# A change to a kernel

A Trainium2 kernel in Tile for eight cores. Each change is traced through the code before it is run; then its result is given, and at the end why.

## The inputs

From the reference program:

~~~python
D_MODEL = 1024
BATCH = 1
SEQ = 1024
DEPTH = 2
N_MIXERS = 2
EPS = 1e-6
A_EXPAND = 2
A_WIDTH = A_EXPAND * D_MODEL
A_CHUNK = 128
A_HEADS = 16
A_HEAD_DIM = A_WIDTH // A_HEADS
B_GROUPS = ((128, 1), (512, 4), (2048, 16))
B_N_GROUPS = len(B_GROUPS)
B_HEADS = 16
B_HEAD_DIM = 64
B_WIDTH = B_HEADS * B_HEAD_DIM
B_QKV = B_N_GROUPS * 3 * B_WIDTH
B_TOTAL_HEADS = B_N_GROUPS * B_HEADS
REL_BUCKETS = 32
REL_EXACT = 8
REL_MAX_DISTANCE = 1024
N_A_LAYERS = (DEPTH + 1) // 2
N_B_LAYERS = DEPTH // 2
NEG_INF = -1e30
kernel_name = "hybrid_gmlp_dilated_attn_encoder"
_drawn_inputs = setup_float32
def setup_float32(seed: int = 0) -> dict:
    key = jax.random.key(0)
    ks = jax.random.split(key, 16)
    f32 = jnp.float32
    x = jax.random.normal(ks[0], (BATCH, SEQ, D_MODEL), f32)
    norm_pre = 1.0 + 0.1 * jax.random.normal(ks[1], (DEPTH, D_MODEL), f32)
    norm_post = 1.0 + 0.1 * jax.random.normal(ks[2], (DEPTH, D_MODEL), f32)
    a_w_in = jax.random.normal(ks[3], (N_A_LAYERS, D_MODEL, 3 * A_WIDTH), f32) * D_MODEL ** -0.5
    a_w_s = jax.random.normal(ks[4], (N_A_LAYERS, A_HEADS, A_CHUNK, A_CHUNK), f32) * A_CHUNK ** -0.5
    a_b_s = 1.0 + 0.1 * jax.random.normal(ks[5], (N_A_LAYERS, A_HEADS, A_CHUNK), f32)
    a_vnorm_g = 1.0 + 0.1 * jax.random.normal(ks[6], (N_A_LAYERS, A_WIDTH), f32)
    a_vnorm_b = 0.1 * jax.random.normal(ks[7], (N_A_LAYERS, A_WIDTH), f32)
    a_w_out = jax.random.normal(ks[8], (N_A_LAYERS, A_WIDTH, D_MODEL), f32) * A_WIDTH ** -0.5
    b_w_in = jax.random.normal(ks[9], (N_B_LAYERS, D_MODEL, B_QKV + B_WIDTH), f32) * D_MODEL ** -0.5
    b_w_out = jax.random.normal(ks[10], (N_B_LAYERS, B_WIDTH, D_MODEL), f32) * B_WIDTH ** -0.5
    rel_bias = 0.5 * jax.random.normal(ks[11], (REL_BUCKETS, B_TOTAL_HEADS), f32)
    return {"x": x, "norm_pre": norm_pre, "norm_post": norm_post,
            "a_w_in": a_w_in, "a_w_s": a_w_s, "a_b_s": a_b_s,
            "a_vnorm_g": a_vnorm_g, "a_vnorm_b": a_vnorm_b, "a_w_out": a_w_out,
            "b_w_in": b_w_in, "b_w_out": b_w_out, "rel_bias": rel_bias}
def setup_float32(seed=0):
    import zlib
    import numpy as np
    out = dict(_drawn_inputs(seed))
    spreads = {}
    factors = {}
    for name, (base, spread) in spreads.items():
        noise = np.random.default_rng([zlib.crc32(name.encode()), seed]).standard_normal(out[name].shape)
        drawn = base * np.exp(spread * noise) if base else spread * noise
        out[name] = __import__('jax').numpy.asarray(drawn.astype(out[name].dtype))
    for name, factor in factors.items():
        out[name] = (out[name] * factor).astype(out[name].dtype)
    return out
def setup_inputs():
    return {k: jnp.asarray(v).astype(jnp.bfloat16) for k, v in setup_float32(0).items()}
~~~

## The kernel

This version passes the check below.

~~~python
import math
from contextlib import ExitStack
import numpy as np
import ml_dtypes
from concourse import mybir
import concourse.bass as bass
from concourse.masks import make_identity
G = [list(range(8))]
ACT = mybir.ActivationFunctionType
ALU = mybir.AluOpType
BF = mybir.dt.bfloat16
F32 = mybir.dt.float32
EPS = 1e-6
L = 384
DILS = (1, 4, 16)
M8 = ("core_a", "core_b", "hbm")
def input_shard_spec():
    return {"x": (None, M8, None), "a_w_s": (None, M8, None, None), "a_b_s": (None, M8, None),
            "a_vnorm_g": (None, M8), "a_vnorm_b": (None, M8)}
def bucket(rel):
    rel = np.asarray(rel, dtype=np.int64)
    ret = np.where(rel > 0, 16, 0)
    n = np.abs(rel)
    nf = np.maximum(n, 1).astype(np.float32)
    large = 8 + (np.log(nf / np.float32(8)) / np.float32(math.log(1024 / 8)) * np.float32(8)).astype(np.int32)
    large = np.minimum(large, 15)
    return ret + np.where(n < 8, n, large)
def onehots():
    oh = np.zeros((33, 3, 2, L), np.float32)
    x = np.arange(L)
    for g, dil in enumerate(DILS):
        for kind in range(2):
            rel = (x - 191) if kind == 0 else (191 - x)
            if g == 2:
                ok = (np.abs(rel) <= 128) & (rel % 2 == 0)
                b = bucket(rel * 8)
            else:
                ok = np.abs(rel) <= 64
                b = bucket(rel * dil)
            for i in range(L):
                oh[b[i] if ok[i] else 32, g, kind, i] = 1.0
    return oh.reshape(33, 3 * 2 * L).astype(ml_dtypes.bfloat16)
def kernel(tc, ins, outs):
    nc = tc.nc
    x = ins["x"][0]
    out = outs[0][0]
    aw = ins["a_w_in"][0].rearrange("(k p) c -> p k c", p=128)
    awo = ins["a_w_out"][0].rearrange("(k p) c -> p k c", p=128)
    bw = ins["b_w_in"][0].rearrange("(k p) c -> p k c", p=128)
    bwo = ins["b_w_out"][0].rearrange("(k p) c -> p k c", p=128)
    oh_d = nc.inline_tensor(onehots(), "relonehot")
    line_d = nc.dram_tensor("biasline", [2, 6, L], BF)
    with ExitStack() as es:
        es.enter_context(nc.allow_non_contiguous_dma(reason="small parameter loads"))
        es.enter_context(nc.allow_low_precision(reason="bf16 operands"))
        es.enter_context(tc.manual_schedule())
        P = es.enter_context(tc.sbuf_pool(name="const", bufs=1))
        Actx = ExitStack()
        A = Actx.enter_context(tc.sbuf_pool(name="apool", bufs=1))
        W = Actx.enter_context(tc.sbuf_pool(name="work", bufs=2))
        def T(shape, dt, name):
            return P.tile(shape, dt, name=name)
        def TA(shape, dt, name):
            return A.tile(shape, dt, name=name)
        xo = T([128, 1024], BF, "xo")
        nc.scalar.dma_start(out=xo[:], in_=x)
        eps = T([128, 1], F32, "eps")
        nc.vector.memset(eps[:], EPS)
        dmy = T([128, 1], F32, "dmy")
        def table(fn):
            nc.scalar.activation(dmy[:], eps[:], fn)
        table(ACT.Abs_reciprocal_sqrt)
        pid = nc.sync.partition_id()
        wA = [TA([128, 8, 256], BF, f"wA{i}") for i in range(3)]
        nc.sync.dma_start(out=wA[0][:], in_=aw[:, :, bass.ds(pid * 256 + 2048, 256)])
        tab = T([33, 3, 2], BF, "tab")
        nc.vector.memset(tab[:], -1e30)
        vb2 = TA([2, 256], BF, "vb2")
        nc.vector.memset(vb2[:], 1.0)
        g0T = T([128, 8], BF, "g0T")
        g1T = T([128, 8], BF, "g1T")
        nc.sync.dma_start(out=g0T[:], in_=ins["norm_pre"][0].rearrange("(k p) -> p k", p=128))
        oh = TA([33, 3, 2, L], BF, "oh")
        nc.sync.dma_start(out=oh[:], in_=oh_d[:, :].rearrange("b (g k x) -> b g k x", g=3, k=2))
        nc.sync.dma_start(out=tab[0:32], in_=ins["rel_bias"].rearrange("b (g h) -> b g h", g=3)[:, :, bass.ds(pid * 2, 2)])
        ws = TA([128, 2, 128], BF, "ws")
        nc.sync.dma_start(out=ws[:], in_=ins["a_w_s"][0].rearrange("h p q -> p h q"))
        bs2 = TA([2, 2, 128], BF, "bs2")
        nc.sync.dma_start(out=bs2[1:2], in_=ins["a_b_s"][0].unsqueeze(0))
        nc.sync.dma_start(out=vb2[0:1], in_=ins["a_vnorm_b"][:, :])
        ident = T([128, 128], BF, "ident")
        make_identity(nc, ident[:])
        flip = T([128, 128], BF, "flip")
        nc.gpsimd.memset(flip[:], 0.0)
        nc.gpsimd.affine_select(out=flip[:], in_=flip[:], compare_op=ALU.not_equal, fill=1.0, base=-127,
                                pattern=[[1, 128]], channel_multiplier=1)
        ones_bf = T([128, 1], BF, "ones_bf")
        nc.vector.memset(ones_bf[:], 1.0)
        mhalf = T([128, 8], F32, "mhalf")
        nc.vector.memset(mhalf[:], -0.5)
        junk = T([128, 1024], BF, "junk")
        junk2 = T([128, 512], BF, "junk2")
        ps = es.enter_context(tc.psum_pool(name="ps", bufs=4))
        def bank(shape, dt, tag="bk"):
            return ps.tile(shape, dt, name=tag)
        def rstd_of(dst, parts, name):
            b0 = T([128, 1], F32, name)
            nc.vector.tensor_scalar(b0[:], parts[0], 1.0 / 1024, EPS, op0=ALU.mult, op1=ALU.add)
            nc.scalar.activation(dst, parts[1], ACT.Abs_reciprocal_sqrt, scale=1.0 / 1024, bias=b0[:])
        def to_hT(src, r, gT, hs, hr, name):
            h = T([128, 1024], BF, "h_" + name)
            for c in range(2):
                nc.vector.tensor_scalar(h[:, 512 * c:512 * c + 512], src[:, 512 * c:512 * c + 512], r, None, op0=ALU.mult)
            ph = [bank([128, 4, 128], BF), bank([128, 4, 128], BF)]
            for k in range(8):
                nc.tensor.transpose(ph[k // 4][:, k % 4], h[:, k * 128:(k + 1) * 128], ident[:])
            for i in range(4):
                nc.vector.tensor_tensor(hs[i][:], ph[i // 2][:, 2 * (i % 2):2 * (i % 2) + 2],
                                        gT[:, 2 * i:2 * i + 2].unsqueeze(2).to_broadcast([128, 2, 128]), op=ALU.mult)
            with tc.collective(replica_groups=G, shared_outs=[t[:] for t in hr], sems=4) as cc:
                for i in range(4):
                    inc = cc.remote_dma_broadcast_einops(hr[i][:], hs[i][:], remote_sem=cc.sems[i], repeat="R p k f -> S p k R f")
                for i in range(4):
                    cc.wait_inc(cc.sems[i], inc, acquire=[hr[i][:]])
        def hTv(hr, k, hf):
            return hr[k // 2][:, k % 2, 4 * hf:4 * hf + 4, :].rearrange("p r f -> p (r f)")
        qM = [[T([128, 1024], BF, f"qM{g}{h}") for h in range(2)] for g in range(3)]
        kM = [[T([128, 1024], BF, f"kM{g}{h}") for h in range(2)] for g in range(3)]
        vt = T([128, 3, 8, 192], BF, "vt")
        mxb = T([128, 24, 65], BF, "mxb")
        oth = [slice(64, 128), slice(0, 64)]
        for g in range(3):
            for h in range(2):
                nc.gpsimd.memset(kM[g][h][oth[h]], 1.0)
        nc.gpsimd.memset(vt[:].rearrange("p g b x -> p (g b) x")[:, :, 64:128], 1.0)
        sso = T([128, 2], F32, "sso")
        ro = T([128, 1], F32, "ro")
        nc.scalar.activation(junk[:, 0:512], xo[:, 0:512], ACT.Square, accum_out=sso[:, 0:1])
        nc.vector.tensor_tensor_reduce(junk2[:], xo[:, 512:1024], xo[:, 512:1024], 1.0, 0.0, op0=ALU.mult, op1=ALU.add,
                                       accum_out=sso[:, 1:2])
        rstd_of(ro[:], (sso[:, 1:2], sso[:, 0:1]), "b0x")
        hs0 = [T([128, 2, 128], BF, f"hs0_{i}") for i in range(4)]
        hrA = [T([128, 2, 8, 128], BF, f"hr{i}") for i in range(4)]
        to_hT(xo[:], ro[:], g0T, hs0, hrA, "a")
        table(ACT.Gelu_apprx_tanh)
        def gate(dst, src):
            nc.vector.tensor_copy(dst, src)
        gate(wA[1][0:1, 0, 0:1], hs0[3][0:1, 0, 0:1])
        nc.sync.dma_start(out=wA[1][:], in_=aw[:, :, bass.ds(pid * 256, 256)])
        nc.sync.dma_start(out=wA[2][:], in_=aw[:, :, bass.ds(pid * 256 + 4096, 256)])
        wsT = TA([128, 2, 128], BF, "wsT")
        pw = bank([128, 2, 128], BF)
        for h in range(2):
            nc.tensor.transpose(pw[:, h], ws[:, h], ident[:])
        nc.vector.tensor_copy(wsT[:], pw[:])
        pr = bank([1, 256], F32)
        nc.tensor.matmul(pr[:], ones_bf[:], wsT[:].rearrange("p h q -> p (h q)"), start=True, stop=True)
        nc.vector.tensor_copy(bs2[0:1].rearrange("p h q -> p (h q)"), pr[:])
        Rb = TA([128, 2, 128], BF, "Rb")
        pR = bank([128, 2, 128], F32)
        for h in range(2):
            nc.tensor.matmul(pR[:, h], vb2[:, h * 128:(h + 1) * 128], bs2[:, h], start=True, stop=True)
        nc.vector.tensor_copy(Rb[:], pR[:])
        lsb = TA([2, 3, 2, L], BF, "lsb")
        for g in range(3):
            for kind in range(2):
                pb = bank([2, L], F32)
                nc.tensor.matmul(pb[:], tab[:, g, :], oh[:, g, kind, :], start=True, stop=True)
                nc.scalar.copy(lsb[:, g, kind, :], pb[:])
        nc.sync.dma_start(out=g1T[:], in_=ins["norm_pre"][1].rearrange("(k p) -> p k", p=128))
        for kind in range(2):
            nc.sync.dma_start(out=line_d[kind].rearrange("(g h) x -> h g x", g=3), in_=lsb[:, :, kind, :])
        Bn = T([128, 2, 4, 256], BF, "Bn")
        B2 = T([128, 2, 2, 128], BF, "B2")
        lh = line_d[:, :, :].tensor
        for kind in range(2):
            for gh in range(4):
                nc.sync.dma_start(out=Bn[:, kind, gh, :], in_=bass.AP(lh, (kind * 6 + gh) * L, [[1, 128], [1, 256]]))
            nc.sync.dma_start(out=B2[:, kind], in_=bass.AP(lh, (kind * 6 + 4) * L + 64, [[1, 128], [L, 2], [1, 128]]))
        for g in range(3):
            for h in range(2):
                nc.vector.memset(qM[g][h][oth[h]], 0.0)
        nc.vector.memset(mxb[:], 0.0)
        woA = [T([128, 2, 1024], BF, f"woA{i}") for i in range(8)]
        wB = [T([128, 8, 128], BF, f"wB{j}") for j in range(10)]
        Gb = T([128, 256], BF, "Gb")
        Gp = [T([128, 1024], BF, f"Gp{i}") for i in range(2)]
        order = [0, 1, 3, 4, 6, 7, 9, 2, 5, 8]
        def load_wB(js):
            for j in js:
                nc.sync.dma_start(out=wB[j][:], in_=bw[:, :, bass.ds(pid * 128 + j * 1024, 128)])
        nc.sync.dma_start(out=Gb[:], in_=ins["a_vnorm_g"][0].partition_broadcast(128))
        for i in range(2):
            nc.sync.dma_start(out=woA[i][:], in_=awo[:, 2 * i:2 * i + 2])
        vg = [TA([128, 2, 256], BF, f"vg{t}") for t in range(4)]
        stt = TA([128, 8, 6], F32, "stt")
        sta = TA([128, 8, 8, 6], F32, "sta")
        pv = [bank([128, 2, 256], F32, "o") for _ in range(4)]
        for k in range(8):
            for t in range(8):
                nc.tensor.matmul(pv[t // 2][:, t % 2], hrA[k // 2][:, k % 2, t], wA[0][:, k], start=(k == 0 and t % 2 == 0),
                                 stop=(k == 7), skip_group_check=True)
        for t2 in range(4):
            nc.scalar.activation(vg[t2][:], pv[t2][:], ACT.Gelu_apprx_tanh)
            for i in range(2):
                nc.vector.bn_stats(stt[:, 2 * t2 + i, :], vg[t2][:, i])
        with tc.collective(replica_groups=G, shared_outs=[sta[:]], sems=1) as cc:
            inc = cc.remote_dma_broadcast_einops(sta[:].rearrange("p r t s -> p r (t s)"), stt[:].rearrange("p t s -> p (t s)"),
                                                 remote_sem=cc.sems[0], repeat="R p f -> S p R f")
            cc.wait_inc(cc.sems[0], inc, acquire=[sta[:]])
        gate2 = nc.gpsimd.tensor_copy
        gate2(woA[2][0:1, 0, 0:1], sta[0:1, 0, 0, 0:1])
        for i in range(2, 8):
            nc.sync.dma_start(out=woA[i][:], in_=awo[:, 2 * i:2 * i + 2])
        nc.sync.dma_start(out=Gp[0][:], in_=ins["norm_post"][0].partition_broadcast(128))
        load_wB(order[0:1])
        ug = [[TA([128, 4, 128], BF, f"ug{h}{hf}") for hf in range(2)] for h in range(2)]
        def proj_ug(h, hf, mid=None):
            pp = []
            for wi in (1, 2):
                p = bank([128, 512], F32, "o")
                for k in range(8):
                    nc.tensor.matmul(p[:], wA[wi][:, k, 128 * h:128 * h + 128], hTv(hrA, k, hf), start=(k == 0), stop=(k == 7))
                pp.append(p)
            u = W.tile([128, 512], BF, name="u")
            th = W.tile([128, 512], BF, name="th")
            tu = W.tile([128, 512], BF, name="tu")
            nc.scalar.activation(u[:], pp[0][:], ACT.Gelu_apprx_tanh)
            nc.scalar.activation(th[:], pp[1][:], ACT.Tanh, scale=0.5)
            if mid is not None:
                mid()
            nc.vector.scalar_tensor_tensor(tu[:], th[:], 1.0, u[:], op0=ALU.add, op1=ALU.mult)
            nc.vector.scalar_tensor_tensor(ug[h][hf][:].rearrange("p t f -> p (t f)"), pp[1][:], 0.5, tu[:], op0=ALU.mult, op1=ALU.mult)
        mv = TA([128, 8, 2], F32, "mv")
        rstd = T([128, 8], F32, "rstd")
        vn = [TA([128, 4, 256], BF, f"vn{i}") for i in range(2)]
        vc = [TA([128, 4, 256], BF, f"vc{i}") for i in range(2)]
        def ln_stats():
            for t in range(8):
                nc.vector.bn_aggr(mv[:, t, :], sta[:, :, t, :])
            nc.gpsimd.tensor_scalar(rstd[:], mv[:, :, 1], 1.0, EPS, op0=ALU.mult, op1=ALU.add)
            nc.gpsimd.tensor_tensor(rstd[:], rstd[:], mhalf[:], op=ALU.pow)
        def ln_apply():
            for t in range(8):
                nc.vector.tensor_scalar(vn[t // 4][:, t % 4], vg[t // 2][:, t % 2], mv[:, t, 0:1], rstd[:, t:t + 1],
                                        op0=ALU.subtract, op1=ALU.mult)
                if t % 4 == 3:
                    nc.vector.tensor_tensor(vc[t // 4][:], vn[t // 4][:], Gb[:].unsqueeze(1).to_broadcast([128, 4, 256]), op=ALU.mult)
        ys = [TA([128, 8, 128], BF, f"ys{h}") for h in range(2)]
        yr = [TA([128, 8, 128], BF, f"yr{h}") for h in range(2)]
        def spatial(h):
            for t4 in range(2):
                pg = bank([128, 4, 128], F32)
                nc.tensor.matmul(pg[:], ident[:], Rb[:, h].unsqueeze(1).to_broadcast([128, 4, 128]), start=True, stop=False,
                                 skip_group_check=True)
                for t in range(4):
                    nc.tensor.matmul(pg[:, t], vc[t4][:, t, 128 * h:128 * h + 128], wsT[:, h], start=False, stop=True,
                                     skip_group_check=True)
                nc.vector.tensor_tensor(ys[h][:, 4 * t4:4 * t4 + 4], pg[:], ug[h][t4][:], op=ALU.mult)
        def send_y(h):
            with tc.collective(replica_groups=G, shared_outs=[yr[h][:]], sems=1) as cc:
                inc = cc.remote_dma_broadcast_einops(yr[h][:], ys[h][:], remote_sem=cc.sems[0], rearrange="R p S f -> S p R f")
                cc.wait_inc(cc.sems[0], inc, acquire=[yr[h][:]])
        proj_ug(0, 0, ln_stats)
        ln_apply()
        proj_ug(0, 1)
        proj_ug(1, 0)
        spatial(0)
        send_y(0)
        gate2(wB[order[1]][0:1, 0, 0:1], yr[0][0:1, 0, 0:1])
        load_wB(order[1:3])
        BnN = T([128, 4, 256], BF, "BnN")
        B2N = T([128, 2, 128], BF, "B2N")
        for c in range(2):
            pf = bank([128, 2, 256], F32)
            nc.tensor.matmul(pf[:], flip[:], Bn[:, 0, 2 * c:2 * c + 2], start=True, stop=True)
            nc.scalar.copy(BnN[:, 2 * c:2 * c + 2], pf[:])
        pf = bank([128, 2, 128], F32)
        nc.tensor.matmul(pf[:], flip[:], B2[:, 0], start=True, stop=True)
        nc.scalar.copy(B2N[:], pf[:])
        proj_ug(1, 1)
        spatial(1)
        send_y(1)
        gate2(wB[order[3]][0:1, 0, 0:1], yr[1][0:1, 0, 0:1])
        load_wB(order[3:])
        table(ACT.Abs_reciprocal_sqrt)
        def post(po, i, res, dst, name, finish_r):
            s2 = T([128, 2], F32, "s2" + name)
            rr = T([128, 1], F32, "rr" + name)
            t1 = T([128, 1024], F32, "t1")
            b0 = T([128, 1], F32, "b0" + name)
            for c in range(2):
                cs = slice(c * 512, c * 512 + 512)
                nc.scalar.activation(junk[:, cs], po[c][:], ACT.Square, accum_out=s2[:, c:c + 1])
                nc.vector.tensor_tensor(t1[:, cs], po[c][:], Gp[i][:, cs], op=ALU.mult)
                if c == 0:
                    nc.vector.tensor_scalar(b0[:], s2[:, 0:1], 1.0 / 1024, EPS, op0=ALU.mult, op1=ALU.add)
            finish_r(rr[:], s2[:, 1:2], b0)
            for c in range(2):
                cs = slice(c * 512, c * 512 + 512)
                nc.vector.scalar_tensor_tensor(dst[:, cs], t1[:, cs], rr[:], res[:, cs], op0=ALU.mult, op1=ALU.add)
        def r_table(dst, part, b0):
            nc.scalar.activation(dst, part, ACT.Abs_reciprocal_sqrt, scale=1.0 / 1024, bias=b0[:])
        def r_lnexp(dst, part, b0):
            nc.scalar.activation(dst, part, ACT.Ln, scale=1.0 / 1024, bias=b0[:])
            nc.scalar.activation(dst, dst, ACT.Exp, scale=-0.5)
        x1 = T([128, 1024], BF, "x1")
        po = [bank([128, 512], F32) for c in range(2)]
        for h in range(2):
            for c in range(2):
                for R in range(8):
                    nc.tensor.matmul(po[c][:], yr[h][:, R], woA[R][:, h, c * 512:(c + 1) * 512],
                                     start=(h == 0 and R == 0), stop=(h == 1 and R == 7))
        post(po, 0, xo, x1, "a", r_table)
        ss = T([128, 2], F32, "ss")
        r2 = T([128, 1], F32, "r2")
        for c in range(2):
            nc.scalar.activation(junk[:, 512 * c:512 * c + 512], x1[:, 512 * c:512 * c + 512], ACT.Square, accum_out=ss[:, c:c + 1])
        rstd_of(r2[:], (ss[:, 0:1], ss[:, 1:2]), "b0h")
        hs1 = [T([128, 2, 128], BF, f"hs1_{i}") for i in range(4)]
        hrB = [T([128, 2, 8, 128], BF, f"hr{i}") for i in range(4)]
        to_hT(x1[:], r2[:], g1T, hs1, hrB, "b")
        table(ACT.Exp)
        woB = [T([128, 2, 1024], BF, f"woA{i}") for i in range(4)]
        gate2(woB[0][0:1, 0, 0:1], hrB[3][0:1, 0, 0, 0:1])
        for i in range(4):
            nc.sync.dma_start(out=woB[i][:], in_=bwo[:, 2 * i:2 * i + 2])
        nc.sync.dma_start(out=Gp[1][:], in_=ins["norm_post"][1].partition_broadcast(128))
        Actx.close()
        W = es.enter_context(tc.tile_pool(name="work2", bufs=3, reuse_waits="tile"))
        sg = T([128, 1024], BF, "sg")
        mx = T([128, 24, 2], F32, "mx")
        nM = T([65, 1024], BF, "nM")
        ybs = T([128, 8, 128], BF, "ybs")
        ybr = T([128, 8, 128], BF, "ybr")
        own = [slice(0, 64), slice(64, 128)]
        def blocks(g):
            res = []
            for b in range(8):
                if g == 0:
                    lo, hi, base = 0, 1024, 128 * b
                elif g == 1:
                    lo, hi, base = 256 * (b // 2), 256 * (b // 2) + 256, 128 * b
                else:
                    res.append((128 * b, 128 * b, 128, 0))
                    continue
                s = max(lo, base - 64)
                e = min(hi, base + 192)
                res.append((base, s, e - s, s - (base - 64)))
            return res
        def grp(ap, g, hf):
            if g == 0:
                return ap[:, 512 * hf:512 * hf + 512]
            if g == 1:
                return ap.rearrange("p (r i) -> p i r", r=4)[:, 128 * hf:128 * hf + 128, :]
            return ap.rearrange("p (c a) -> p a c", c=8)[:, 64 * hf:64 * hf + 64, :]
        def tokview(ap, g):
            if g == 0:
                return ap
            if g == 1:
                return ap.rearrange("p (i r) -> p i r", r=4)
            return ap.rearrange("p (a c) -> p a c", c=8)
        def ordered(ap, g):
            if g == 0:
                return ap
            if g == 1:
                return ap.rearrange("p (i r) -> p r i", r=4)
            return ap.rearrange("p (a c) -> p c a", c=8)
        def bias(kind, g, h):
            if g < 2:
                return BnN[:, 2 * g + h] if kind == 0 else Bn[:, 1, 2 * g + h]
            return B2N[:, h] if kind == 0 else B2[:, 1, h]
        def evac_qk(p, g, which, hf):
            dst = (qM if which == 0 else kM)[g]
            for h in range(2):
                d = grp(dst[h][own[h]], g, hf)
                s = tokview(p[own[h]], g)
                sc = 0.125 if which == 0 else 1.0
                nc.scalar.activation(d, s, ACT.Copy, scale=sc)
        def proj_qk(g, which, fill):
            for hf in range(2):
                p = bank([128, 512], F32, "o")
                for k in range(8):
                    nc.tensor.matmul(p[:], wB[3 * g + which][:, k], hTv(hrB, k, hf), start=(k == 0), stop=(k == 7))
                evac_qk(p, g, which, hf)
                for f in fill[2 * hf:2 * hf + 2]:
                    f()
        def pass1(g):
            bl = blocks(g)
            per = 4 if g == 2 else 2
            st = 512 // per
            def unit(h, b):
                pS = bank([128, 512], F32)
                for i in range(per):
                    q0, k0, n, j0 = bl[b + i]
                    nc.tensor.matmul(pS[:, i * st:i * st + n], qM[g][h][:, q0:q0 + 128], kM[g][h][:, k0:k0 + n], start=True, stop=True)
                for i in range(per):
                    q0, k0, n, j0 = bl[b + i]
                    jk = W.tile([128, 256], BF, name="jk")
                    nc.vector.tensor_tensor_reduce(jk[:, 0:n], pS[:, i * st:i * st + n], bias(0, g, h)[:, j0:j0 + n], 1.0, -3e38,
                                                   op0=ALU.add, op1=ALU.max, accum_out=mx[:, g * 8 + b + i, 1 - h:2 - h])
                if h == 1 and b + per == 8:
                    nc.vector.tensor_copy(mxb[:, g * 8:g * 8 + 8, 0:65:64], mx[:, g * 8:g * 8 + 8])
            return [lambda h=h, b=b: unit(h, b) for h in range(2) for b in range(0, 8, per)]
        def proj_gate(fill):
            for hf in range(2):
                p = bank([128, 512], F32, "o")
                for k in range(8):
                    nc.tensor.matmul(p[:], wB[9][:, k], hTv(hrB, k, hf), start=(k == 0), stop=(k == 7))
                th = W.tile([128, 512], BF, name="th")
                nc.scalar.activation(th[:], p[:], ACT.Tanh, scale=0.5)
                t2 = W.tile([128, 512], BF, name="tu")
                nc.vector.tensor_scalar(t2[:], th[:], 0.5, 0.5, op0=ALU.mult, op1=ALU.add)
                nc.vector.tensor_tensor(sg[:, 512 * hf:512 * hf + 512], t2[:], p[:], op=ALU.mult)
                for f in fill[2 * hf:2 * hf + 2]:
                    f()
        def proj_v(g, b4):
            p = bank([128, 4, 2, 64], F32, "o")
            for i in range(4):
                b = b4 * 4 + i
                for k in range(8):
                    hh = hrB[k // 2][:, k % 2].rearrange("p r f -> p (r f)")
                    if g == 0:
                        lt = hh[:, 128 * b:128 * b + 128]
                    elif g == 1:
                        lt = hh.rearrange("p (i r) -> p r i", r=4)[:, b // 2, 128 * (b % 2):128 * (b % 2) + 128]
                    else:
                        lt = hh.rearrange("p (a c) -> p c a", c=8)[:, b]
                    nc.tensor.matmul(p[:, i], lt, wB[3 * g + 2][:, k], start=(k == 0), stop=(k == 7))
            d = vt[:, g, 4 * b4:4 * b4 + 4].rearrange("p k (s x) -> p k s x", x=64)[:, :, 0::2, :]
            nc.vector.tensor_copy(d, p[:])
        def maxima():
            for hf in range(2):
                R = [bank([65, 512], F32) for g in range(3)]
                for g in range(3):
                    for b in range(8):
                        rhs = ident[:]
                        if g == 0:
                            if b // 4 != hf:
                                continue
                            o = R[g][:, 128 * (b % 4):128 * (b % 4) + 128]
                        elif g == 1:
                            if b % 2 != hf:
                                continue
                            o = ordered(R[g][:], 1)[:, b // 2]
                        else:
                            rhs = ident[:, 64 * hf:64 * hf + 64]
                            o = ordered(R[g][:], 2)[:, b]
                        nc.tensor.matmul(o, mxb[:, g * 8 + b, :], rhs, start=True, stop=True)
                m0 = W.tile([65, 512], BF, name="m0")
                m1 = W.tile([65, 512], BF, name="m1")
                nc.scalar.activation(m0[:], R[0][:], ACT.Copy, scale=-1.0)
                nc.vector.scalar_tensor_tensor(m1[:], R[1][:], -1.0, m0[:], op0=ALU.mult, op1=ALU.min)
                nc.vector.scalar_tensor_tensor(nM[:, 512 * hf:512 * hf + 512], R[2][:], -1.0, m1[:], op0=ALU.mult, op1=ALU.min)
            for g in range(3):
                for h in range(2):
                    row = slice(64 - 64 * h, 65 - 64 * h)
                    d = qM[g][h][row]
                    if g == 1:
                        d = d.rearrange("p (r i) -> p r i", r=4)
                    elif g == 2:
                        d = d.rearrange("p (c a) -> p c a", c=8)
                    s = ordered(nM[row], g)
                    (nc.vector.tensor_copy if h == 0 else nc.scalar.copy)(d, s)
        pq = [[bank([128, 512], F32, "o") for hf in range(2)] for _ in range(2)]
        for i in range(4):
            for which in range(2):
                for hf in range(2):
                    for k in (2 * i, 2 * i + 1):
                        nc.tensor.matmul(pq[which][hf][:], wB[which][:, k], hTv(hrB, k, hf), start=(k == 0), stop=(k == 7))
        for which in range(2):
            for hf in range(2):
                evac_qk(pq[which][hf], 0, which, hf)
        f0, f1, f2 = pass1(0), pass1(1), pass1(2)
        proj_qk(1, 0, f0[0:4])
        proj_qk(1, 1, f0[4:8])
        proj_qk(2, 0, f1[0:4])
        proj_qk(2, 1, f1[4:8])
        proj_gate(f2)
        nc.scalar.preload_act_table_set("natural_log_exp_and_others")
        proj_v(0, 0)
        proj_v(0, 1)
        maxima()
        proj_v(1, 0)
        proj_v(1, 1)
        proj_v(2, 0)
        proj_v(2, 1)
        units = []
        for h in range(2):
            for g in (2, 1, 0):
                per = 4 if g == 2 else 2
                for b in range(0, 8, per):
                    units.append((h, g, b, per))
        o = [[None, None], [None, None]]
        first = [[True, True], [True, True]]
        def scores(u):
            h, g, b, per = u
            bl = blocks(g)
            pS = bank([128, 512], F32)
            pt = W.tile([128, 512], BF, name="pt")
            info = []
            off = 0
            same = all(bl[b + i][2:] == bl[b][2:] for i in range(per))
            if same:
                n, j0 = bl[b][2:]
                nc.tensor.matmul(pS[:, 0:per * n].rearrange("p (a n) -> p a n", a=per), flip[:],
                                 bias(1, g, h)[:, j0:j0 + n].unsqueeze(1).to_broadcast([128, per, n]), start=True, stop=False,
                                 skip_group_check=True)
            for i in range(per):
                k0, q0, n, j0 = bl[b + i]
                reg = pS[:, off:off + n]
                if not same:
                    nc.tensor.matmul(reg, flip[:], bias(1, g, h)[:, j0:j0 + n], start=True, stop=False, skip_group_check=True)
                nc.tensor.matmul(reg, kM[g][h][:, k0:k0 + 128], qM[g][h][:, q0:q0 + n], start=False, stop=True, skip_group_check=True)
                info.append((b + i, q0, n, off))
                off += n
            nc.scalar.activation(pt[:, 0:off], pS[:, 0:off], ACT.Exp)
            return pt, info
        def weighted(u, pt, info):
            h, g, b0, per = u
            if o[h][0] is None:
                o[h] = [bank([128, 512], F32, "o") for _ in range(2)]
            for b, q0, n, off in info:
                lv = vt[:, g, b, 64 * h:64 * h + 128]
                p_ = pt[:, off:off + n]
                for hf in range(2):
                    if g == 0:
                        base, lim = 0, 512
                    elif g == 1:
                        base, lim = 256 * (b // 2), 128
                    else:
                        base, lim = 128 * b, 64
                    s = max(q0 - base, lim * hf)
                    e = min(q0 - base + n, lim * hf + lim)
                    if e <= s:
                        continue
                    if g == 0:
                        oo = o[h][hf][:, s - 512 * hf:e - 512 * hf]
                    elif g == 1:
                        oo = ordered(o[h][hf][:], 1)[:, b // 2, s - 128 * hf:e - 128 * hf]
                    else:
                        oo = ordered(o[h][hf][:], 2)[:, b, s - 64 * hf:e - 64 * hf]
                    nc.tensor.matmul(oo, lv, p_[:, s - (q0 - base):e - (q0 - base)], start=first[h][hf],
                                     stop=(g == 0 and b == 4 + 3 * hf), skip_group_check=True)
                    first[h][hf] = False
        def normalize(h, hf):
            dp = oth[h]
            ld = W.tile([128, 512], F32, name="ld")
            rd = W.tile([128, 512], BF, name="rd")
            sr = W.tile([128, 512], BF, name="sr")
            nc.scalar.activation(ld[own[h]], o[h][hf][dp], ACT.Ln)
            nc.scalar.activation(rd[own[h]], ld[own[h]], ACT.Exp, scale=-1.0)
            nc.vector.tensor_tensor(sr[own[h]], rd[own[h]], sg[own[h], 512 * hf:512 * hf + 512], op=ALU.mult)
            nc.vector.tensor_tensor(ybs[own[h], 4 * hf:4 * hf + 4].rearrange("p s f -> p (s f)"), o[h][hf][own[h]], sr[own[h]], op=ALU.mult)
        def retire(p):
            weighted(*p)
            h, g, b, per = p[0]
            if g == 0 and b >= 4:
                normalize(h, (b - 4) // 2)
        pend = []
        for u in units:
            pend.append((u,) + scores(u))
            if len(pend) > 2:
                retire(pend.pop(0))
        for p in pend:
            retire(p)
        with tc.collective(replica_groups=G, shared_outs=[ybr[:]], sems=1) as cc:
            inc = cc.remote_dma_broadcast_einops(ybr[:], ybs[:], remote_sem=cc.sems[0], rearrange="R p S f -> S p R f")
            cc.wait_inc(cc.sems[0], inc, acquire=[ybr[:]])
        po = [bank([128, 512], F32) for c in range(2)]
        for c in range(2):
            for R in range(8):
                nc.tensor.matmul(po[c][:], ybr[:, R], woB[R // 2][:, R % 2, c * 512:(c + 1) * 512], start=(R == 0), stop=(R == 7))
        x2 = T([128, 1024], BF, "x2")
        post(po, 1, x1, x2, "b", r_lnexp)
        fin = [T([128, 8, 256], BF, f"woA{4 + i}") for i in range(4)]
        with tc.collective(replica_groups=G, shared_outs=[f[:] for f in fin], sems=4) as cc:
            for i in range(4):
                inc = cc.remote_dma_broadcast_einops(fin[i][:], x2[:, 256 * i:256 * i + 256], remote_sem=cc.sems[i], repeat="R p f -> S p R f")
            for i in range(4):
                cc.wait_inc(cc.sems[i], inc, acquire=[fin[i][:]])
        for i in range(4):
            nc.sync.dma_start(out=out[:, 256 * i:256 * i + 256].rearrange("(r p) f -> p r f", r=8), in_=fin[i][:])
~~~

## The check

Each version is built for the chip and then run in the instruction-level simulator with its race detector on. The run must end, and the outputs must be finite and agree with the reference within bounds. A version can fail by a data race, a semaphore race, a deadlock, NaN or inf, wrong values, a read of memory that it has not written, or a refusal by the build. The simulator fills memory that was never written with NaN and refuses most reads of bytes that still belong to an earlier tile. Tile gives a tile its slot at its first write; tiles of one tag take their slots in the order in which the code first writes them, while other ready work may be reordered; a deadlock over slots is found when the kernel is built.

## Change 1, to the kernel above

~~~diff
--- before.py
+++ after.py
@@ -5,6 +5,7 @@
 from concourse import mybir
 import concourse.bass as bass
 from concourse.masks import make_identity
+from concourse.replica_groups import get_cc_xor_peer_info
 G = [list(range(8))]
 ACT = mybir.ActivationFunctionType
 ALU = mybir.AluOpType
@@ -575,9 +576,17 @@
         post(po, 1, x1, x2, "b", r_lnexp)
         fin = [T([128, 8, 256], BF, f"woA{4 + i}") for i in range(4)]
         with tc.collective(replica_groups=G, shared_outs=[f[:] for f in fin], sems=4) as cc:
-            for i in range(4):
-                inc = cc.remote_dma_broadcast_einops(fin[i][:], x2[:, 256 * i:256 * i + 256], remote_sem=cc.sems[i], repeat="R p f -> S p R f")
-            for i in range(4):
-                cc.wait_inc(cc.sems[i], inc, acquire=[fin[i][:]])
+            for arm in tc.SwitchCoreId([mybir.EngineType.Pool], n=128):
+                rank = arm.logical % 8
+                total = 0
+                for r in range(8):
+                    total += bin(get_cc_xor_peer_info(arm.logical - rank + r, r).peer_dma_mask).count("1")
+                peer = get_cc_xor_peer_info(arm.logical, rank)
+                for i in range(4):
+                    cc.remote_dma(fin[i][:, rank], x2[:, 256 * i:256 * i + 256], remote_sem=cc.sems[i],
+                                  pid=peer.peer_pid, routing_id=peer.peer_routing_id, dma_engine_mask=peer.peer_dma_mask)
+                if rank == 0:
+                    for i in range(4):
+                        cc.wait_inc(cc.sems[i], total, acquire=[fin[i][:]])
         for i in range(4):
             nc.sync.dma_start(out=out[:, 256 * i:256 * i + 256].rearrange("(r p) f -> p r f", r=8), in_=fin[i][:])
~~~

### Trace

1. Hunks.
 - Import of `get_cc_xor_peer_info`: a new name, used only in the last collective.
 - The closing exchange: four `remote_dma_broadcast_einops` calls and four unconditional `cc.wait_inc` calls are removed. In their place stands `for arm in tc.SwitchCoreId([mybir.EngineType.Pool], n=128)`, with one `cc.remote_dma` per column quarter to one peer, and four waits under `if rank == 0`.
 - Buffers: `x2` (read) and `fin[0..3]`, tags `woA4`..`woA7`, each [128, 8, 256] bf16. Semaphores: `cc.sems[0..3]`. No PSUM is touched. The `nc.sync.dma_start(out=out[...], in_=fin[i][:])` loop is unchanged.

2. Removed block. `repeat="R p f -> S p R f"` delivered each sender R's quarter to every receiver S at `fin[i][:, R]`. After four waits every core held eight slices in each of four buffers. The waits that go with it are `cc.wait_inc(cc.sems[i], inc, acquire=[fin[i][:]])` for i = 0..3, issued on all eight cores. Their consumers, the four output stores, remain on all eight cores because they stand outside the `for arm` loop and outside any condition on `rank`.

3. Destination of the new sends. The peer is `get_cc_xor_peer_info(arm.logical, rank)`, with `rank = arm.logical % 8`.
 - logical 0: rank 0, XOR distance 0, peer logical 0.
 - logical 3: rank 3, 3 xor 3 = 0.
 - logical 7: rank 7, 7 xor 7 = 0.
 - logical 13 (another arm of the 128): rank 5, 13 xor 5 = 8, the first core of that aligned group.
 If the function does what its name says, every sender addresses rank 0 of its own group. No value of `arm.logical` gives a destination other than a rank 0 core. The function body is left out, so the returned `peer_pid` and `peer_routing_id` cannot be checked further.

4. Shapes and coverage on rank 0. `fin[i][:, rank]` is [128, 256] bf16, and `x2[:, 256 * i:256 * i + 256]` is [128, 256] bf16. First trip: rank 0, i = 0 writes slice 0 of `fin[0]`. Middle: rank 3, i = 2 writes slice 3 of `fin[2]` from columns 512..767. Last: rank 7, i = 3 writes slice 7 of `fin[3]` from columns 768..1023. On rank 0 all 32 slices are written once, and no two senders overlap. The output view `"(r p) f -> p r f"` with r = 8 takes slice r as rows 128r..128r+127, which matches. Rank 0's bytes close.

5. Semaphore count on rank 0: could the wait pass early? `total` adds the popcount of `peer_dma_mask` for logical `arm.logical - rank + r` at distance r, for r = 0..7. These are exactly the arguments that sender r uses for its own `peer`. In rank 0's arm, r = 0 contributes its own send and r = 7 that of logical 7. Each quarter has its own `cc.sems[i]`, so one quarter's increments cannot fill another's wait. The Trainium skill's DMA page says each participating engine's last descriptor posts a strongly ordered +1 after that engine's data. If `remote_dma` posts one per engine in the mask, only all senders' completions give `total`. An excess that completes a wait early would need more than one increment per masked engine, and the lines of `remote_dma` are left out. The count is consistent with itself, so it is no finding.

6. Is the sender's source ready? `x2` is written by `scalar_tensor_tensor(dst[:, cs], ...)` on the vector engine, in two 512-column halves inside `post`. Quarters 0 and 1 need c = 0, and quarters 2 and 3 need c = 1. `cc.remote_dma` names `x2[:, ...]` as an operand, so the dependency tracker sees that read, and no manual semaphore was removed on this side. Closed by the named operand.

7. Space and slot. `fin[i]` is 8 * 256 * 2 = 4096 bytes per partition. `woA[4 + i]`, the earlier tile of the same tag, is 2 * 1024 * 2 = 4096 bytes. There is one slot per tag, `bufs=1`, so `fin[0]` takes the bytes of `woA[4]`. The last reads of `woA[4..7]` are the layer-one output matmuls `woA[R][:, h, ...]`, R = 4..7, well before `x2`. `woB` reuses only `woA0`..`woA3`. Before this exchange, therefore, the four slots hold rows of `a_w_out` on every core.

8. Who writes `fin` on ranks 1..7? Search by name: `fin` occurs in the list comprehension, in `shared_outs`, in the `remote_dma` destination, in the rank 0 `acquire` and in the stores. The only write is the `remote_dma` destination, and step 3 puts that in rank 0's SBUF. On logical 3, the arm issues four sends to logical 0, issues no wait, and leaves the switch. No sender targets logical 3. No local copy or memset fills its `fin`.

9. Who reads `fin` on ranks 1..7? `nc.sync.dma_start(out=out[:, ...], in_=fin[i][:])` runs there for i = 0..3, over all eight slices. On logical 3 this reads 4096 bytes per partition from the slot whose last writer was the load `nc.sync.dma_start(out=woA[i][:], in_=awo[...])` for i = 4..7. That is an earlier tile's data under the new tile's name. The check refuses most reads of bytes that still belong to an earlier tile.
 Could `shared_outs=[f[:] for f in fin]` count as the write? It declares destinations that peers may fill; it moves no bytes. In the earlier form the actual bytes came from eight senders. Here none come, so the bytes stay `woA`'s.

10. Could comparing only rank 0's output save it? `out` has no shard map in the printed lines, so whether the other copies of `out` are compared is not visible. That would settle a value comparison only. The refused read takes place while ranks 1..7 execute the store, before any comparison, and those cores run the same program.

11. Race or hang instead? On ranks 1..7 nothing else writes `fin`, so the store has no competing access. No wait stands in those arms, so none can hang. On rank 0 the waits have eight contributors, all of which issue unconditionally, so they are met if the count in step 5 is right. Whether the builder tolerates `acquire` in one arm only depends on lines that are left out.

12. Forecast. The certain fault on every schedule is in the unguarded stores on seven of the eight cores: `fin[0..3]` has no writer there, and the slots still hold `woA[4..7]`. Rank 0's gather looks sound. Wrong values on those cores would be the second consequence, met only if the stale read were allowed. The remaining doubt is whether the collective's declaration marks `fin` as owned, together with a comparison of rank 0 alone. The expected first failure is a read of another tile's bytes.

Verdict before the run: it reads memory that it has not written, or goes out of bounds (chance of passing: 23 in 100).

### Result

The version read memory that it had not written, or went out of bounds.

~~~text
concourse.bass_interp.WorkerFailure: Worker process crashed during simulation: 8 (exit code 1)
Worker 8 raised RuntimeError: Attempt to read data for sbuf tensor woA4_1577 (id: 230) accessed memory that's potentially conflicting with
- woA4_277 (line 63, id: 60)
~~~

## Why change 1 failed

Another version passed the same check. Against the failing version:

~~~diff
--- before.py
+++ after.py
@@ -463,6 +463,9 @@
                         d = d.rearrange("p (c a) -> p c a", c=8)
                     s = ordered(nM[row], g)
                     (nc.vector.tensor_copy if h == 0 else nc.scalar.copy)(d, s)
+        fin = [T([128, 8, 256], BF, f"woA{4 + i}") for i in range(4)]
+        for f in fin:
+            nc.gpsimd.memset(f[:], 0.0)
         pq = [[bank([128, 512], F32, "o") for hf in range(2)] for _ in range(2)]
         for i in range(4):
             for which in range(2):
@@ -574,7 +577,6 @@
                 nc.tensor.matmul(po[c][:], ybr[:, R], woB[R // 2][:, R % 2, c * 512:(c + 1) * 512], start=(R == 0), stop=(R == 7))
         x2 = T([128, 1024], BF, "x2")
         post(po, 1, x1, x2, "b", r_lnexp)
-        fin = [T([128, 8, 256], BF, f"woA{4 + i}") for i in range(4)]
         with tc.collective(replica_groups=G, shared_outs=[f[:] for f in fin], sems=4) as cc:
             for arm in tc.SwitchCoreId([mybir.EngineType.Pool], n=128):
                 rank = arm.logical % 8
~~~

The closing exchange became a gather to one core. `peer = get_cc_xor_peer_info(arm.logical, rank)` with `rank = arm.logical % 8` gives destination 0 for logical 0 to 7 (3 xor 3 = 0), as the name implies; its body is not printed. So only rank 0's `fin[i][:, rank]` slices are written. `shared_outs` moves no bytes. The stores `in_=fin[i][:]` stand after the switch and run on every core.

`fin[0]` carries tag `woA4` in a pool with `bufs=1`: it takes the 4096 bytes per partition of `woA[4]`, last written from `awo`. The message names both tiles: a read for `woA4_1577` (the new one) meets `woA4_277`. The rule is the one the check states: it refuses most reads of bytes that still belong to an earlier tile. `wait_inc` writes nothing.

The repair allocates `fin` earlier (hunk 1, removed from the old place in hunk 2) and adds `nc.gpsimd.memset(f[:], 0.0)` on every core, which gives ranks 1 to 7 the write they lacked. In the passing kernel the `repeat=` push filled `fin` on all cores.

The repair silences the check: ranks 1 to 7 now store zeros, and the version passes, so the accepted result likely rests on rank 0. On a chip, ranks 1 to 7 of the failing version would store old weights in their own `out` (not run); rank 0's data does not depend on them.

The trace in hindsight. The forecast was right, for the right cause. Steps 8 and 9 decided it: no writer of `fin` outside rank 0, and stores on all cores reading `woA` bytes. Step 11 gives a false reason for a true end in "No wait stands in those arms, so none can hang": a count announced in one arm also binds what follows the join, so the stores depend on `total` on ranks 1 to 7 too. They do not hang, because the join pads the other arms up to that count. Recounted and right: 13 xor 5 = 8, 32 slices, 4096 bytes. The result settles step 12's doubt: `shared_outs` does not make the bytes `fin`'s. Step 10's doubt is settled only as likely: the repaired version stores zeros on seven cores and passes. Steps 3 and 5 rested on unprinted function bodies.

To carry over. When an all-to-all broadcast becomes a gather to one core, check that every core still running the later read has a writer for that buffer, above all when its tag reuses an older tile's slot.
